# A change to a kernel

A Trainium2 kernel in Tile for eight cores. Each change is traced through the code before it is run; then its result is given, and at the end why.

## The inputs

From the reference program:

~~~python
D_MODEL = 1024
BATCH = 1
SEQ = 256
DEPTH = 2
N_META = 16
EPS = 1e-6
GATE_CLAMP = 1.0 - 1e-6
CONV_DIM = D_MODEL // 2
CONV_K = 31
MLA_HEADS = D_MODEL // 128
Q_RANK = D_MODEL // 4
KV_RANK = D_MODEL // 8
NOPE_DIM = 64
ROPE_DIM = 32
V_DIM = 64
QK_DIM = NOPE_DIM + ROPE_DIM
ROPE_BASE = 10000.0
Q_BLOCK = 128
HGRN_HEADS = D_MODEL // 256
HGRN_DK = 128
HGRN_DV = (D_MODEL // 2) // HGRN_HEADS
HGRN_CHUNK = 64
D_FF = 4 * D_MODEL
N_BRANCH = 3
SPLIT_SIZES = (
    2 * CONV_DIM,
    Q_RANK,
    KV_RANK,
    ROPE_DIM,
    HGRN_HEADS * HGRN_DK,
    HGRN_HEADS * HGRN_DK,
    HGRN_HEADS * HGRN_DV,
    HGRN_HEADS * HGRN_DV,
    N_BRANCH * D_MODEL,
)
SPLIT_POINTS = tuple(int(s) for s in np.cumsum(SPLIT_SIZES)[:-1])
N_IN = int(sum(SPLIT_SIZES))
kernel_name = 'hybrid_conv_mla_hgrn2_block'
_drawn_inputs = setup_float32
def setup_float32(seed: int = 0) -> dict:
    key = jax.random.key(0)
    ks = iter(jax.random.split(key, 32))
    def nrm(shape, scale):
        return jax.random.normal(next(ks), shape, jnp.float32) * scale
    def gain(shape):
        return 1.0 + 0.1 * nrm(shape, 1.0)
    D = D_MODEL
    return {
        'x': nrm((BATCH, SEQ, D), 1.0),
        'meta': nrm((N_META, D), 1.0),
        'norm1_g': gain((DEPTH, D)),
        'w_in': nrm((DEPTH, D, N_IN), D ** -0.5),
        'conv_w': nrm((DEPTH, CONV_K, CONV_DIM), CONV_K ** -0.5),
        'conv_b': nrm((DEPTH, CONV_DIM), 0.02),
        'conv_ln_g': gain((DEPTH, CONV_DIM)),
        'conv_ln_b': nrm((DEPTH, CONV_DIM), 0.02),
        'w_conv_out': nrm((DEPTH, CONV_DIM, D), CONV_DIM ** -0.5),
        'q_a_norm_g': gain((DEPTH, Q_RANK)),
        'w_uq': nrm((DEPTH, Q_RANK, MLA_HEADS * QK_DIM), Q_RANK ** -0.5),
        'kv_a_norm_g': gain((DEPTH, KV_RANK)),
        'w_ukv': nrm((DEPTH, KV_RANK, MLA_HEADS * (NOPE_DIM + V_DIM)), KV_RANK ** -0.5),
        'q_norm_g': gain((DEPTH, QK_DIM)),
        'k_norm_g': gain((DEPTH, QK_DIM)),
        'w_attn_out': nrm((DEPTH, MLA_HEADS * V_DIM, D), (MLA_HEADS * V_DIM) ** -0.5),
        'hgrn_lb_logits': nrm((DEPTH, HGRN_HEADS * HGRN_DK), 1.0),
        'hgrn_norm_g': gain((DEPTH, HGRN_HEADS * HGRN_DV)),
        'w_hgrn_out': nrm((DEPTH, HGRN_HEADS * HGRN_DV, D), (HGRN_HEADS * HGRN_DV) ** -0.5),
        'w_out': nrm((DEPTH, D, D), D ** -0.5),
        'norm2_g': gain((DEPTH, D)),
        'w_ff1': nrm((DEPTH, D, D_FF), D ** -0.5),
        'w_ff2': nrm((DEPTH, D_FF, D), D_FF ** -0.5),
    }
def setup_float32(seed=0):
    import zlib
    import numpy as np
    out = dict(_drawn_inputs(seed))
    spreads = {}
    factors = {'conv_b': 3.347,
     'conv_ln_b': 6.706,
     'q_a_norm_g': 4.802,
     'kv_a_norm_g': 2.855,
     'q_norm_g': 4.829,
     'k_norm_g': 5.112}
    for name, (base, spread) in spreads.items():
        noise = np.random.default_rng([zlib.crc32(name.encode()), seed]).standard_normal(out[name].shape)
        drawn = base * np.exp(spread * noise) if base else spread * noise
        out[name] = jnp.asarray(drawn.astype(out[name].dtype))
    for name, factor in factors.items():
        out[name] = (out[name] * factor).astype(out[name].dtype)
    return out
def setup_inputs():
    return {k: jnp.asarray(v).astype(jnp.bfloat16) for k, v in setup_float32(0).items()}
~~~

## The kernel

This version passes the check below. Parts that the changes do not touch are left out, as marked.

~~~python
# ... lines 1 to 3 stand in the diff
from concourse import mybir
import concourse.bass as bass
A = mybir.AluOpType
AF = mybir.ActivationFunctionType
BF = mybir.dt.bfloat16
F32 = mybir.dt.float32
U8 = mybir.dt.uint8
AX = mybir.AxisListType.X
T = 272
NM = 16
EPS = 1e-6
# ... lines 15 to 17 left out
def input_shard_spec():
    return {
# ... lines 20 to 25 left out
        "w_uq": (None, None, ALL),
        "w_ukv": (None, None, ALL),
        "conv_w": (None, None, ALL),
        "conv_b": (None, ALL),
        "conv_ln_g": (None, ALL),
        "conv_ln_b": (None, ALL),
        "norm2_g": (None, ALL),
        "hgrn_lb_logits": (None, ("core_a", "core_b")),
        "hgrn_norm_g": (None, ALL),
# ... lines 35 to 79 stand in the diff
    G = [list(range(8))]
    V, S, P, PE, SP = nc.vector, nc.scalar, nc.gpsimd, nc.tensor, nc.sync
    es = ExitStack()
    with es:
        pool = es.enter_context(tc.sbuf_pool(name="main", bufs=1))
        wk = es.enter_context(tc.sbuf_pool(name="wk", bufs=1))
        psp = es.enter_context(tc.psum_pool(name="ps", bufs=7))
        pst = es.enter_context(tc.psum_pool(name="pst", bufs=1))
        def sb(name, shape, dt=BF, tag=None):
            if tag:
                return pool.tile(shape, dt, name=name, tag=tag)
            return pool.tile(shape, dt, name=name)
        def wt(name, shape, dt=BF, tag=None):
            if tag:
                return wk.tile([128, T], F32, name=name, tag=tag)
            return wk.tile(shape, dt, name=name)
        def ps(name, shape=(128, 512)):
            return psp.tile([128, 512], F32, name=name, tag="ps")
        def pt(name):
            return pst.tile([128, 1024], BF, name=name, tag="pt")
        pid = SP.partition_id()
        xt = sb("xt", [128, 2, 1024], tag="pffT")
        xm = sb("xm", [16, 1024])
        SP.dma_start(out=xm[:], in_=ins["meta"][:, :])
        SP.dma_start(out=xt[:], in_=ins["x"][0].rearrange("(t p) c -> p t c", p=128))
        cst = {}
        arrs = _consts()
        def load_const(k):
            a = arrs[k]
            h = nc.inline_tensor(a, name="cst_" + k)
            dt = {np.dtype(np.uint8): U8, np.dtype(np.float32): F32}.get(a.dtype, BF)
            t = sb("c_" + k, list(a.shape), dt)
            SP.dma_start(out=t[:], in_=h.ap() if hasattr(h, "ap") and callable(h.ap) else h[:])
            cst[k] = t
        W = [dict(), dict()]
        def wcols(l, key, off, n, eng=SP):
            t = sb(f"{key}{l}", [128, 8, n], tag="w_" + key)
# ... lines 117 to 187 stand in the diff
                return
            for b in range(3):
                wcols(l, f"gate{b}", pid * 128 + 3488 + 1024 * b, 128)
            for k in ("w_conv_out", "w_attn_out", "w_hgrn_out"):
                t = sb(f"{k}{l}", [128, 4, 128], tag="w_" + k)
                src = ins[k][l].rearrange("(r c p) n -> c r p n", r=8, c=4)
                for c in range(4):
                    SP.dma_start(out=t[:, c, :], in_=src[c])
                W[l][k] = t
            if wo is None:
                load_wo(l)
        def load_wo(l):
            t = sb(f"wout{l}", [128, 8, 128], tag="w_wout")
            SP.dma_start(out=t[:], in_=ins["w_out"][l].rearrange("(k p) c -> p k c", p=128))
            W[l]["out"] = t
        def load_ff(l):
            t = sb(f"ff1{l}", [128, 8, 512], tag="w_ff1")
            SP.dma_start(out=t[:], in_=ins["w_ff1"][l].rearrange("(k p) c -> p k c", p=128))
            W[l]["ff1"] = t
            t = sb(f"ff2{l}", [128, 4, 1024], tag="w_ff2")
# ... lines 208 to 217 stand in the diff
        SP.dma_start(out=xom[:], in_=ins["meta"][:, bass.ds(pid * 128, 128)])
# ... lines 219 to 230 stand in the diff
        ocq = const_col("ocq", 96 * EPS / 256, BF)
        onesb = sb("onesb", [128, 128])
        P.memset(onesb[:], 1.0)
        onesf = sb("onesf", [8, 128], F32)
        P.memset(onesf[:], 1.0)
        onesT = sb("onesT", [128, T], F32)
        P.memset(onesT[:], 1.0)
        X = {}
        X["cst", 0] = sb("x_cst0", [16, T], F32)
        for k in ("cv", "at", "hg"):
            X[k, 0] = sb(f"x_{k}0", [128, 4, T])
        X["xa", 0] = sb("x_xa0", [128, 4, T], F32)
        X["mix", 0] = sb("x_mix0", [128, 8, T])
        X["x1", 0] = sb("x_x10", [128, 8, T])
        X["s1", 0] = sb("x_s10", [8, T], F32)
        bufs = list(X.values())
        for k, _ in list(X):
            X[k, 1] = X[k, 0]
        X["ff", 0] = sb("x_ff0", [128, 8, T])
        X["x2", 0] = sb("x_x2", [128, 8, T])
        X["x2l", 0] = sb("x_x2l", [128, 8, T])
        X["s2", 0] = sb("x_s2", [8, T], F32)
        X["ff", 1] = sb("x_ff1", [128, 8, 2, 128])
        X["fin", 1] = sb("x_fin", [128, 2, 8, 128])
        bufs += list(X.values())[16:]
        keys = list(X)
        cc = es.enter_context(tc.collective(replica_groups=G, shared_outs=[b[:] for b in bufs], sems=len(keys)))
        sem = {k: cc.sems[i] for i, k in enumerate(keys)}
        def send(k, src, pat, a2a=False, **sizes):
            kw = dict(rearrange=pat) if a2a else dict(repeat=pat)
            if sizes:
# ... lines 262 to 315 stand in the diff
        V.memset(AmatM[:], 0.0)
        bb = sb("bb", [128, 1 + T], F32)
        V.memset(bb[:, 0:1], 0.0)
        hp = sb("hp", [128, 30 + T])
        V.memset(hp[:], 0.0)
        q8 = sb("q8", [128, T]); k8 = sb("k8", [128, T]); q16 = sb("q16", [128, T]); k16 = sb("k16", [128, T])
        for t in (q8, k8, q16, k16):
            P.memset(t[:], 0.0)
        def rsqrt_bcast(name, src, n, scale, bias):
            l_ = wt(name + "_l", [128, T], F32, "rs_l")
            S.activation(l_[0:n], src, AF.Ln, scale=scale, bias=bias[0:n])
            r_ = wt(name + "_r", [128, T], F32)
            S.activation(r_[0:n], l_[0:n], AF.Exp, scale=-0.5)
            return r_
# ... lines 330 to 344 left out
        S.activation(junk[0:16], xm[:], AF.Square, accum_out=ss[0:16, 0:1])
        S.activation(junk[:], xt[:, 0], AF.Square, accum_out=ss[:, 1:2])
        S.activation(junk[:], xt[:, 1], AF.Square, accum_out=ss[:, 2:3])
        idf = sb("idf", [128, 128], F32)
        V.tensor_copy(idf[:], ident[:])
        pss0 = ps("pss0")
        for j, (t0, n) in enumerate(TILES):
            PE.matmul(pss0[:, t0 : t0 + n], lhsT=ss[0:n, j : j + 1].to_broadcast([n, 128]), rhs=idf[0:n, 0:n], start=True, stop=True)
        xgh = sb("xgh", [128, 8, T])
        xgl = sb("xgl", [128, 8, T], tag="pff0")
        for k in range(8):
            p = psp.tile([128, 1024], BF, name=f"ptx{k}", tag="ps")
# ... lines 357 to 374 stand in the diff
            for i, xx in enumerate((xh, xl)):
                for k in range(8):
                    PE.matmul(pA_[0:64, 0:T], lhsT=w["wa"][:, k], rhs=xx[:, k], start=(i == 0 and k == 0), stop=(i == 1 and k == 7))
            ua = sb(f"ua{l}", [64, T], F32, tag="ua")
            V.tensor_tensor(out=ua[:], in0=pA_[0:64, 0:T], in1=rs[0:64], op=A.mult)
            send(("xa", l), ua[:], "R (c p) f -> S (R p) c f", p=16)
# ... lines 381 to 395 stand in the diff
            bs = bb[:, 0:T].rearrange("p (j e) -> p j e", e=8)[:, :, 0]
            bm = b3[:, :, 3]
            be = b3[:, :, 7]
            d = wt("d", [128, T], F32, "fe")
            V.tensor_tensor(out=d[:].rearrange("p (j e) -> p j e", e=8), in0=b3, in1=bm.unsqueeze(2).to_broadcast([128, 34, 8]), op=A.subtract)
            sm = wt("sm", [128, 2, 34], F32)
            V.tensor_tensor(out=sm[:, 0], in0=bm, in1=bs, op=A.subtract)
            V.tensor_tensor(out=sm[:, 1], in0=be, in1=bm, op=A.subtract)
            E1 = wt("E1", [128, T]); E2 = wt("E2", [128, T])
            S.activation(E1[:], d[:], AF.Exp)
            S.activation(E2[:], d[:], AF.Exp, scale=-1.0)
            em = wt("em", [128, 2, 34], F32)
            S.activation(em[:], sm[:], AF.Exp)
# ... lines 409 to 434 left out
            V.tensor_tensor(out=v4(q8)[:, :, 1], in0=v4(qt)[:, :, 1], in1=emv[:, 0, :, 1].unsqueeze(2).to_broadcast([128, 17, 8]), op=A.mult)
            V.tensor_tensor(out=v4(k8)[:, :, 0], in0=v4(kt)[:, :, 0], in1=emv[:, 1, :, 0].unsqueeze(2).to_broadcast([128, 17, 8]), op=A.mult)
            def v5(t):
                return t[:, 16:T].rearrange("p (c h j e) -> p c h j e", h=2, j=2, e=8)
            for hf_ in range(2):
                V.tensor_tensor(out=v5(q16)[:, :, 1, hf_], in0=v5(qt)[:, :, 1, hf_], in1=f16w[:, 0, :, 1, hf_].unsqueeze(2).to_broadcast([128, 8, 8]), op=A.mult)
                V.tensor_tensor(out=v5(k16)[:, :, 0, hf_], in0=v5(kt)[:, :, 0, hf_], in1=f16w[:, 1, :, 0, hf_].unsqueeze(2).to_broadcast([128, 8, 8]), op=A.mult)
            q32 = wt("q32", [128, T]); k32 = wt("k32", [128, T])
            V.tensor_tensor(out=k32[:].rearrange("p (j e) -> p j e", e=8), in0=kt[:].rearrange("p (j e) -> p j e", e=8), in1=f32_[:, 1].unsqueeze(2).to_broadcast([128, 34, 8]), op=A.mult)
            V.tensor_tensor(out=q32[:].rearrange("p (j e) -> p j e", e=8), in0=qt[:].rearrange("p (j e) -> p j e", e=8), in1=f32_[:, 0].unsqueeze(2).to_broadcast([128, 34, 8]), op=A.mult)
            phi = ps("phi")
            phv = phi[:, 0:384].rearrange("p (t v) -> p t v", t=3)
# ... lines 447 to 485 stand in the diff
            PE.matmul(pm[:, 0:T], lhsT=onesb[:], rhs=sqkv[:], start=True, stop=True)
            rkv = rsqrt_bcast("rkv", pm[:, 0:T], 128, 1.0 / 128, eps)
            ckvn = wt("ckvn", [128, T], F32, "ckvn")
# ... lines 489 to 492 left out
            pk = ps("pk"); pk2 = ps("pk2")
            PE.matmul(pk[0:96, 0:T], lhsT=w["ukv"][:, 0:96], rhs=ckvn[:], start=True, stop=False)
            PE.matmul(pk[0:96, 0:T], lhsT=cst["sel"][:, 0], rhs=xa[:, 3], start=False, stop=True)
            PE.matmul(pk2[0:96, 0:T], lhsT=cst["sel"][:, 1], rhs=xa[:, 3], start=True, stop=True)
            pq = ps("pq"); pq2 = ps("pq2")
            for s_, p_ in ((0, pq), (1, pq2)):
# ... lines 499 to 508 left out
            S.activation(sqk[:], pk[0:96, 0:T], AF.Square)
            sqq = wt("sqq", [96, T])
            S.activation(sqq[:], pq[0:96, 0:T], AF.Square)
            pmk = ps("pmk")
            PE.matmul(pmk[0:96, 0:T], lhsT=onesb[0:96, 0:96], rhs=sqk[:], start=True, stop=True)
            rk = rsqrt_bcast("rk", pmk[0:96, 0:T], 96, 1.0 / 96, eps)
            pqs = ps("pqs")
# ... lines 516 to 518 left out
                PE.matmul(pqs[0:n, i : i + 1], lhsT=sqcq[:, 1, t0 : t0 + n], rhs=ocq[:], start=False, stop=True)
            lq = wt("lq", [128, 3], F32); rq = wt("rq", [128, 3], F32)
            S.activation(lq[:, 1:3], pqs[:, 1:3], AF.Ln, bias=epsq[:])
# ... lines 522 to 527 stand in the diff
                V.tensor_tensor(out=t1[0:96], in0=p1_[0:96, 0:T], in1=w["rt"][:, j, 0], op=A.mult)
                V.tensor_tensor(out=t2[0:96], in0=p2_[0:96, 0:T], in1=w["rt"][:, j, 1], op=A.mult)
                V.tensor_tensor(out=t3[0:96], in0=t1[0:96], in1=t2[0:96], op=A.add)
                fin[nm] = t3
# ... lines 532 to 536 left out
            for i, (t0, n) in enumerate(TILES):
                kn = t0 + n
                psc = ps(f"psc{i}")
                PE.matmul(psc[0:n, 0:kn], lhsT=qf[0:96, t0 : t0 + n], rhs=kf[0:96, 0:kn], start=True, stop=False)
# ... lines 541 to 585 left out
            for a in range(2):
                for j in range(4):
                    if a == 1 and j == 3:
                        continue
                    PE.matmul(pU[j][:, a * 128 : a * 128 + 128], lhsT=kT[32 * j : 32 * j + 32, a + 1], rhs=vv[32 * j : 32 * j + 32, a + 1], start=True, stop=True, tile_position=(32 * j, 0))
            St = wt("St", [128, 8, 128])
            V.tensor_copy(St[:, 0], pUM[:, 0:128])
            for j in range(7):
                V.scalar_tensor_tensor(out=St[:, j + 1], in0=St[:, j], scalar=a32[:, j : j + 1], in1=pU[j % 4][:, (j // 4) * 128 : (j // 4) * 128 + 128], op0=A.mult, op1=A.add)
            pO = ps("pO")
            PE.matmul(pO[:, 0:16], lhsT=vv[0:16, 0], rhs=AmatM[:], start=True, stop=False)
            for a in range(2):
                t0 = TILES[a + 1][0]
                PE.matmul(pO[:, t0 : t0 + 128], lhsT=vv[:, a + 1], rhs=Amat[:, a], start=False, stop=False)
            for j in range(8):
                PE.matmul(pO[:, 16 + 32 * j : 48 + 32 * j], lhsT=St[:, j], rhs=q32[:, 16 + 32 * j : 48 + 32 * j], start=False, stop=(j == 7))
            sqo = wt("sqo", [128, T])
# ... lines 603 to 642 stand in the diff
                py = ps(f"py{b}")
# ... lines 644 to 650 stand in the diff
            mix = sb(f"mix{l}", [128, T], tag="mix")
            V.tensor_tensor(out=mix[:], in0=s01[:], in1=gy[2][:], op=A.add)
            send(("mix", l), mix[:], "R p f -> S p R f")
            if l == 0:
                load_win(1)
                load_mid(1, False)
# ... lines 657 to 663 stand in the diff
            emit_stat(("s1", l), x1, f"st1{l}")
            hid = wt("hid", [128, 4, T])
            for m in range(4):
                p1 = ps(f"pff{m}")
                mm8(p1[:, 0:T], w["ff1"], slice(m * 128, m * 128 + 128), X["x1", l])
                if m % 2:
                    rl = wt("rl", [128, T], F32, "fe")
                    S.activation(rl[:], p1[:, 0:T], AF.Relu)
                    S.activation(hid[:, m], rl[:], AF.Square)
                else:
                    rl = wt("rl", [128, T], F32, "ff")
                    V.tensor_scalar(out=rl[:], in0=p1[:, 0:T], scalar1=0.0, scalar2=None, op0=A.max)
                    V.tensor_tensor(out=hid[:, m], in0=rl[:], in1=rl[:], op=A.mult)
            if l == 0:
# ... lines 678 to 689 left out
                pm2 = ps("pm2")
                PE.matmul(pm2[:, 0:T], lhsT=onesf[:], rhs=X["s1", l][:], start=True, stop=True)
                l2 = wt("l2", [128, T], F32, "fa"); r2 = wt("r2", [128, T], F32, "fb")
                S.activation(l2[:], pm2[:, 0:T], AF.Ln, scale=1.0 / 1024, bias=eps[:])
                S.activation(r2[:], l2[:], AF.Exp, scale=-1.0)
                psu = ps("psu")
                for r in range(8):
                    PE.matmul(psu[:, 0:T], lhsT=ident[:], rhs=X["ff", 0][:, r], start=(r == 0), stop=(r == 7))
                t5 = wt("t5", [128, T], F32, "fd")
                V.tensor_tensor(out=t5[:], in0=psu[:, 0:T], in1=r2[:], op=A.mult)
                x2 = sb("xres2", [128, T], F32)
                V.tensor_tensor(out=x2[:], in0=t5[:], in1=x1[:], op=A.add)
# ... lines 702 to 711 stand in the diff
                for hf_ in range(2):
                    p2 = ps(f"pT{j}{hf_}")
                    for m in range(4):
                        PE.matmul(p2[:], lhsT=hid[:, m, 16 + j * 128 : 144 + j * 128], rhs=w["ff2"][:, m, hf_ * 512 : hf_ * 512 + 512], start=(m == 0), stop=(m == 3))
                    src = p2[:].rearrange("p (s c) -> p s c", c=128)
                    if hf_:
                        S.activation(pff[:, 4:8, j], src, AF.Copy)
                    else:
                        V.tensor_copy(pff[:, 0:4, j], src)
            send(("ff", 1), pff[:], "R p S t c -> S p R t c", a2a=True)
            pm2 = ps("pm2")
            for j in range(2):
                PE.matmul(pm2[:, j : j + 1], lhsT=X["s1", l][:, 16 + j * 128 : 144 + j * 128], rhs=onesf[:, 0:1], start=True, stop=True)
# ... lines 725 to 743 left out
        def emit_stat(key, xf, nm):
            sq = wt("sq_st", [128, T])
            S.activation(sq[:], xf[:], AF.Square)
            pss = ps("pss")
            PE.matmul(pss[0:1, 0:T], lhsT=onesb[:, 0:1], rhs=sq[:], start=True, stop=True)
            st = sb(nm, [1, T], F32, tag="st")
            S.activation(st[:], pss[0:1, 0:T], AF.Copy)
            send(key, st[:], "R p f -> S (R p) f")
        x2 = layer(0, h, xres, xgh, xgl, rs)
# ... lines 753 to 759 left out
~~~

## The check

Each version is built for the chip and then run in the instruction-level simulator with its race detector on. The run must end, and the outputs must be finite and agree with the reference within bounds. A version can fail by a data race, a semaphore race, a deadlock, NaN or inf, wrong values, a read of memory that it has not written, or a refusal by the build. The simulator fills memory that was never written with NaN and refuses most reads of bytes that still belong to an earlier tile. Tile gives a tile its slot at its first write; tiles of one tag take their slots in the order in which the code first writes them, while other ready work may be reordered; a deadlock over slots is found when the kernel is built. The race detector takes semaphore waits and drains, with what follows from them, as order. Queue order serves between TensorE's matmuls and transposes, except in the row-tile case below; on another engine it does not order a compute instruction's write after an earlier compute instruction's read, whatever the distance. It also counts as data races, when nothing orders them, two engines on one PSUM bank and 32-partition quadrant, reads included; two matmuls from different row tiles of one tiling mode into one bank and quadrant; and two Pool instructions in which different Q7 cores both read or both write the same 16 partitions, the cores being counted from each operand's start partition. A wait on an engine's compute instruction covers its earlier compute instructions. Most reads of SBUF or PSUM bytes last written under another tensor's name are refused, padding included.

## Change 1, to the kernel above

~~~diff
--- before.py
+++ after.py
@@ -1,3 +1,4 @@
+import math
 import numpy as np
 import ml_dtypes
 from contextlib import ExitStack
@@ -35,45 +36,46 @@
     }
 def _consts():
     bf = ml_dtypes.bfloat16
-    c = {}
-    c["ident"] = np.eye(128).astype(bf)
-    half = 16
-    pos = np.arange(T, dtype=np.float64)
-    inv = 10000.0 ** (-np.arange(half) / half)
-    ang = pos[:, None] * inv[None]
-    cosE = np.ones((96, T))
-    sinE = np.zeros((96, T))
-    cosE[64:80] = cosE[80:96] = np.cos(ang).T
-    sinE[64:80] = sinE[80:96] = np.sin(ang).T
-    for i in range(16):
-        sinE[64 + i] *= -1
-    c["cs"] = np.stack([cosE, sinE], 1).astype(np.float32)
-    sel = np.zeros((128, 2, 96), np.float32)
-    for i in range(32):
-        src = (i // 4) * 16 + i % 4
-        sel[src, 0, 64 + i] = 1
-        sel[src, 1, 64 + (i + 16) % 32] = 1
-    c["sel"] = sel
     q = np.arange(128)
-    c["cmask"] = np.where(q[None, :] <= q[:, None], 0.0, -1e30).astype(bf)
+    ident = np.eye(128)
+    cmask = np.where(q[None, :] <= q[:, None], 0.0, -1e30)
+    e2 = np.zeros((128, 64))
+    e2[q, q % 64] = 1
+    s2 = np.zeros((128, 4))
+    s2[:64, 0] = 1
+    s2[:64, 3] = 1
     s, t = q[:, None], q[None, :]
     m8 = (s // 8 == t // 8) & (s <= t)
     m16 = (s // 16 == t // 16) & (s // 8 < t // 8)
     m32 = (s // 32 == t // 32) & (s // 16 < t // 16)
     m = np.stack([m8, m16, m32], 1)
-    c["hm"] = np.repeat(m[:, :, None, :], 2, axis=2).astype(np.uint8)
-    e2 = np.zeros((128, 64))
-    e2[np.arange(128), np.arange(128) % 64] = 1
-    c["e2"] = e2.astype(bf)
-    cs = np.zeros((16, 2, 64), np.float32)
-    cs[0::2, 0] = 1.0 / 512
-    cs[1::2, 1] = 1.0 / 512
-    c["csel"] = cs
-    s2 = np.zeros((64, 2, 2))
-    s2[:, 0, 0] = 1
-    s2[:, 1, 1] = 1
-    c["s2"] = s2.astype(bf)
-    return c
+    hm = np.repeat(m[:, :, None, :], 2, axis=2).astype(np.uint8)
+    half = 16
+    pos = np.arange(T, dtype=np.float64)
+    inv = 10000.0 ** (-np.arange(half) / half)
+    ang = pos[:, None] * inv[None]
+    fp = np.zeros((128, 2 * T + 192 + 128 + 96), np.float32)
+    fp[:96, 0:T] = 1
+    fp[64:80, 0:T] = fp[80:96, 0:T] = np.cos(ang).T
+    fp[64:80, T : 2 * T] = -np.sin(ang).T
+    fp[80:96, T : 2 * T] = np.sin(ang).T
+    o = 2 * T
+    for i in range(32):
+        src = (i // 4) * 16 + i % 4
+        fp[src, o + 64 + i] = 1
+        fp[src, o + 96 + 64 + (i + 16) % 32] = 1
+    o += 192
+    fp[0:16:2, o : o + 64] = 1.0 / 512
+    fp[1:16:2, o + 64 : o + 128] = 1.0 / 512
+    o += 128
+    for i in range(32):
+        fp[64 + (i + 16) % 32, o + 64 + i] = 1
+    return {
+        "ident": ident.astype(bf),
+        "bfp": np.concatenate([cmask, e2, s2], 1).astype(bf),
+        "hm": hm,
+        "fp": fp,
+    }
 def kernel(tc, ins, outs):
     nc = tc.nc
     out = outs[0]
@@ -117,71 +119,71 @@
             eng.dma_start(out=t[:], in_=ins["w_in"][l, :, off if isinstance(off, slice) else bass.ds(off, n)].rearrange("(k p) c -> p k c", p=128))
             W[l][key] = t
         hh = pid // 2
-        rows = sb("rows", [64, 128])
-        V.memset(rows[:], 0.0)
+        rowsA = sb("rowsA", [16, 128])
+        rowsB = sb("rowsB", [32, 128])
+        V.memset(rowsB[:], 0.0)
+        cwr = sb("cwr", [16, 2, 2, 64])
+        V.memset(cwr[:], 0.0)
+        wa = sb("wa", [128, 8, 64])
+        V.memset(wa[:, :, 48:64], 0.0)
+        uqT = sb("uqT", [128, 2, 2, 96], F32)
+        V.memset(uqT[:], 0.0)
+        ukvT = sb("ukvT", [128, 192], F32)
+        V.memset(ukvT[:], 0.0)
         load_const("ident")
+        SP.dma_start(out=rowsA[:], in_=ins["norm1_g"].rearrange("l (k p) -> (l k) p", p=128))
         ri = {}
         nrow = [0]
-        def row(key, ap, n):
+        def rows2(key, ap, n, m=1):
             r = nrow[0]
-            SP.dma_start(out=rows[r : r + 1, 0:n], in_=ap)
-            ri[key] = r
-            nrow[0] += 1
-        ri["g1_0"] = 0
-        SP.dma_start(out=rows[0:8, :], in_=ins["norm1_g"][0].rearrange("(k p) -> k p", p=128))
-        nrow[0] = 8
+            SP.dma_start(out=rowsB[r : r + 2 * m, 0:n], in_=ap)
+            for l in range(2):
+                for j in range(m):
+                    ri[f"{key}{j if m > 1 else ''}_{l}"] = r + m * l + j
+            nrow[0] += 2 * m
+        def wcols2(l, key, t, dst, off):
+            SP.dma_start(out=dst, in_=ins["w_in"][l, :, off].rearrange("(k p) c -> p k c", p=128))
+            W[l][key] = t
         def load_win(l):
-            t = sb(f"wa{l}", [128, 8, 64], tag="w_wa")
-            P.memset(t[:], 0.0)
-            for o, off, n in ((0, 1024, 32), (32, 1280, 16), (48, 1408, 4)):
-                SP.dma_start(out=t[:, :, o : o + n], in_=ins["w_in"][l, :, bass.ds(pid * n + off, n)].rearrange("(k p) c -> p k c", p=128))
-            W[l]["wa"] = t
+            ds = bass.ds
+            for o, off, n in ((0, 1024, 16), (16, 1152, 16), (32, 1280, 16), (48, 1408, 4)):
+                wcols2(l, "wa", wa, wa[:, :, o : o + n], ds(pid * n + off, n))
             wcols(l, "hf", hh * 128 + 1952, 128)
+            t = sb(f"cv{l}", [128, 8, 2, 2, 64], tag="w_cv")
+            for j in (1, 0):
+                wcols2(l, "cv", t, t[:, :, j, 0], ds(pid * 64 + 512 * j, 64))
+            if l == 0:
+                load_small()
             wcols(l, "hq", hh * 128 + 1440, 128)
             t = sb(f"hi{l}", [128, 8, 128], tag="w_hi")
-            SP.dma_start(out=t[:, :, 0:64], in_=ins["w_in"][l, :, bass.ds(pid * 64 + 2464, 64)].rearrange("(k p) c -> p k c", p=128))
-            SP.dma_start(out=t[:, :, 64:128], in_=ins["w_in"][l, :, bass.ds((hh * 4 + 1 - pid) * 64 + 2464, 64)].rearrange("(k p) c -> p k c", p=128))
-            W[l]["hi"] = t
-            t = sb(f"cv{l}", [128, 8, 2, 2, 64], tag="w_cv")
-            for j in range(2):
-                SP.dma_start(out=t[:, :, j, 0], in_=ins["w_in"][l, :, bass.ds(pid * 64 + 512 * j, 64)].rearrange("(k p) c -> p k c", p=128))
-            W[l]["cv"] = t
+            wcols2(l, "hi", t, t[:, :, 0:64], ds(pid * 64 + 2464, 64))
+            wcols2(l, "hi", t, t[:, :, 64:128], ds((hh * 4 + 1 - pid) * 64 + 2464, 64))
             wcols(l, "hg", pid * 64 + 2976, 64)
-        def load_small(l):
-            row(f"g2_{l}", ins["norm2_g"][l : l + 1, :], 128)
-            if l == 1:
-                row("g1_1", ins["norm1_g"][1:2, bass.ds(pid * 128, 128)], 128)
-            for j in range(2):
-                row(f"qa{j}_{l}", ins["q_a_norm_g"][l : l + 1].rearrange("o (r c p) -> c o r p", r=8, c=2)[j], 128)
-            row(f"kva_{l}", ins["kv_a_norm_g"][l : l + 1, :], 128)
-            row(f"qn_{l}", ins["q_norm_g"][l : l + 1, :], 96)
-            row(f"kn_{l}", ins["k_norm_g"][l : l + 1, :], 96)
-            for nm in ("q", "k"):
-                g_ = ins[f"{nm}_norm_g"]
-                r = nrow[0]
-                SP.dma_start(out=rows[r : r + 1, 64:80], in_=g_[l : l + 1, 80:96])
-                SP.dma_start(out=rows[r : r + 1, 80:96], in_=g_[l : l + 1, 64:80])
-                ri[f"{nm}s_{l}"] = r
-                nrow[0] += 1
-            row(f"cb_{l}", ins["conv_b"][l : l + 1, :], 64)
-            row(f"lng_{l}", ins["conv_ln_g"][l : l + 1, :], 64)
-            row(f"lnb_{l}", ins["conv_ln_b"][l : l + 1, :], 64)
-            row(f"hgn_{l}", ins["hgrn_norm_g"][l : l + 1, :], 64)
-            row(f"lb_{l}", ins["hgrn_lb_logits"][l : l + 1, :], 128)
-            cw = sb(f"cwr{l}", [16, 128])
-            V.memset(cw[:], 0.0)
-            cwf = ins["conv_w"][l].flatten()
-            SP.dma_start(out=cw[0:15, :], in_=cwf[0 : 15 * 128].rearrange("(i c) -> i c", c=128))
-            SP.dma_start(out=cw[15:16, 0:64], in_=cwf[15 * 128 : 15 * 128 + 64].rearrange("(i c) -> i c", c=64))
-            W[l]["cwr"] = cw
-            t = sb(f"wuq{l}", [128, 2, 96])
-            uqv = ins["w_uq"][l].rearrange("(r c p) n -> c r p n", r=8, c=2)
-            for c in range(2):
-                SP.dma_start(out=t[:, c, :], in_=uqv[c])
-            W[l]["uq"] = t
-            t = sb(f"wukv{l}", [128, 128])
-            SP.dma_start(out=t[:], in_=ins["w_ukv"][l])
-            W[l]["ukv"] = t
+        def load_small():
+            SP.dma_start(out=cwr[:, :, 0, :], in_=ins["conv_w"][:, 0:31:2, :].rearrange("l i c -> i l c"))
+            SP.dma_start(out=cwr[0:15, :, 1, :], in_=ins["conv_w"][:, 1:31:2, :].rearrange("l i c -> i l c"))
+            load_const("bfp")
+            rows2("cb", ins["conv_b"][:, :], 64)
+            rows2("qn", ins["q_norm_g"][:, :], 96)
+            rows2("kn", ins["k_norm_g"][:, :], 96)
+            rows2("qa", ins["q_a_norm_g"].rearrange("l (k p) -> (l k) p", p=128), 128, 2)
+            rows2("kva", ins["kv_a_norm_g"][:, :], 128)
+            rows2("lng", ins["conv_ln_g"][:, :], 64)
+            rows2("lnb", ins["conv_ln_b"][:, :], 64)
+            rows2("hgn", ins["hgrn_norm_g"][:, :], 64)
+            rows2("lb", ins["hgrn_lb_logits"][:, :], 128)
+            rows2("g2", ins["norm2_g"][:, :], 128)
+            ri["g1_1"] = nrow[0]
+            SP.dma_start(out=rowsB[nrow[0] : nrow[0] + 1, :], in_=ins["norm1_g"][1:2, bass.ds(pid * 128, 128)])
+            nrow[0] += 1
+            t = sb("wuq", [128, 4, 96])
+            SP.dma_start(out=t[:], in_=ins["w_uq"].rearrange("l (k p) c -> p (l k) c", p=128))
+            W[0]["uq"], W[1]["uq"] = t[:, 0:2], t[:, 2:4]
+            t = sb("wukv", [128, 2, 128])
+            SP.dma_start(out=t[:], in_=ins["w_ukv"].rearrange("l p c -> p l c"))
+            W[0]["ukv"], W[1]["ukv"] = t[:, 0], t[:, 1]
+            load_const("fp")
+            load_const("hm")
         def load_mid(l, wo=None):
             if wo:
                 load_wo(l)
@@ -208,10 +210,6 @@
             SP.dma_start(out=t[:], in_=ins["w_ff2"][l].rearrange("(k p) c -> p k c", p=128))
             W[l]["ff2"] = t
         load_win(0)
-        load_small(0)
-        load_small(1)
-        for k in ("cs", "sel", "cmask", "hm", "e2", "csel", "s2"):
-            load_const(k)
         xo = sb("xo", [128, 2, 128])
         xom = sb("xom", [16, 128])
         SP.dma_start(out=xo[:], in_=ins["x"][0, :, bass.ds(pid * 128, 128)].rearrange("(t p) c -> p t c", p=128))
@@ -219,12 +217,30 @@
         load_mid(0)
         load_ff(0)
         ident = cst["ident"]
+        bfp, fpk = cst["bfp"], cst["fp"]
+        cst["cmask"], cst["e2"] = bfp[:, 0:128], bfp[:, 128:192]
+        cst["s2"] = bfp[0:64, 192:196].rearrange("p (a b) -> p a b", a=2)
+        cst["cs"] = fpk[0:96, 0 : 2 * T].rearrange("p (a t) -> p a t", a=2)
+        cst["sel"] = fpk[:, 2 * T : 2 * T + 192].rearrange("p (a t) -> p a t", a=2)
+        cst["csel"] = fpk[0:16, 2 * T + 192 : 2 * T + 320].rearrange("p (a t) -> p a t", a=2)
+        swp = fpk[0:96, 2 * T + 320 : 2 * T + 416]
         def const_col(name, v, dt=F32):
             t = sb(name, [128, 1], dt)
             P.memset(t[:], v)
             return t
         eps = const_col("eps", EPS)
-        eps4 = const_col("eps4", 4 * EPS)
+        c64 = const_col("c64", 2.0**-64)
+        n64 = const_col("n64", -64 * math.log(2.0))
+        S.preload_act_table_set("natural_log_exp_and_others")
+        def sigm(dst, src, nm, n=128, tag=None):
+            e = wt(nm + "E", [128, T], F32, tag or "sgE")
+            if len(dst.shape) == 3:
+                ev = e[0:n, 0 : dst.shape[1] * dst.shape[2]].rearrange("p (a b) -> p a b", a=dst.shape[1])
+            else:
+                ev = e[0:n, 0 : dst.shape[1]]
+            S.activation(ev, src, AF.Exp, scale=-1.0)
+            S.activation(ev, ev, AF.Ln, scale=2.0**-64, bias=c64[0:n])
+            S.activation(dst, ev, AF.Exp, scale=-1.0, bias=n64[0:n])
         epsq = const_col("epsq", 96 * EPS * EPS)
         one = const_col("one", 1.0)
         o96 = const_col("o96", 1.0, BF)
@@ -262,54 +278,57 @@
                 kw["sizes"] = sizes
             inc = cc.remote_dma_broadcast_einops(X[k][:], src, remote_sem=sem[k], **kw)
             cc.wait_inc(sem[k], inc, acquire=[X[k][:]])
-        nrows = nrow[0]
-        pr = pt("prow")
-        PE.transpose(pr[:, 0:64], rows[:, :], ident[0:64, 0:64])
-        cols = sb("cols", [128, 64], F32)
-        V.tensor_copy(cols[:], pr[:, 0:64])
+        pr = pt("prowA")
+        PE.transpose(pr[:, 0:16], rowsA[:, :], ident[0:16, 0:16])
+        colsA = sb("colsA", [128, 16], F32)
+        V.tensor_copy(colsA[:], pr[:, 0:16])
+        cols = sb("cols", [128, 32], F32)
+        swc = sb("swc", [96, 4], F32)
+        def load_cols():
+            pr = pt("prowB")
+            PE.transpose(pr[:, 0:32], rowsB[:, :], ident[0:32, 0:32])
+            V.tensor_copy(cols[:], pr[:, 0:32])
+            r = ri["qn_0"]
+            pw_ = ps("pswc")
+            PE.matmul(pw_[0:96, 0:4], lhsT=swp, rhs=cols[0:96, r : r + 4], start=True, stop=True)
+            V.tensor_copy(swc[:], pw_[0:96, 0:4])
         def col(key, n=128):
             return cols[0:n, ri[key] : ri[key] + 1]
+        rtT = sb("rtT", [96, 2, 2, T], F32)
+        cdT = sb("cdT", [128, 16, 64])
         def prep(l):
             w = W[l]
             P.tensor_copy(w["cv"][:, :, :, 1, :], w["cv"][:, :, :, 0, :])
             p = pt(f"pcw{l}")
-            PE.transpose(p[:, 0:16], w["cwr"][:, :], ident[0:16, 0:16])
+            PE.transpose(p[:, 0:16], cwr[:, l].rearrange("p a b -> p (a b)"), ident[0:16, 0:16])
             cwT = sb(f"cwT{l}", [128, 16])
             V.tensor_copy(cwT[:], p[:, 0:16])
-            cd = sb(f"cd{l}", [128, 16, 64], tag="cd")
-            V.tensor_tensor(out=cd[:], in0=cst["e2"][:].unsqueeze(1).to_broadcast([128, 16, 64]),
+            V.tensor_tensor(out=cdT[:], in0=cst["e2"].unsqueeze(1).to_broadcast([128, 16, 64]),
                             in1=cwT[:].unsqueeze(2).to_broadcast([128, 16, 64]), op=A.mult)
-            w["cd"] = cd
-            uq = sb(f"uqs{l}", [128, 2, 2, 96], F32, tag="uqs")
-            P.memset(uq[:], 0.0)
+            w["cd"] = cdT
             for j in range(2):
                 g_ = col(f"qa{j}_{l}")
-                V.tensor_scalar(out=uq[:, j, 0], in0=w["uq"][:, j], scalar1=g_, scalar2=None, op0=A.mult)
-                V.tensor_scalar(out=uq[:, j, 1, 64:80], in0=w["uq"][:, j, 80:96], scalar1=g_, scalar2=None, op0=A.mult)
-                V.tensor_scalar(out=uq[:, j, 1, 80:96], in0=w["uq"][:, j, 64:80], scalar1=g_, scalar2=None, op0=A.mult)
-            w["uq"] = uq
-            ukv = sb(f"ukvs{l}", [128, 192], F32, tag="ukvs")
-            P.memset(ukv[:], 0.0)
-            V.tensor_scalar(out=ukv[:, 0:64], in0=w["ukv"][:, 0:64], scalar1=col(f"kva_{l}"), scalar2=None, op0=A.mult)
-            V.tensor_scalar(out=ukv[:, 96:160], in0=w["ukv"][:, 64:128], scalar1=col(f"kva_{l}"), scalar2=None, op0=A.mult)
-            w["ukv"] = ukv
-            rt = sb(f"rt{l}", [96, 2, 2, T], F32, tag="rt")
+                V.tensor_scalar(out=uqT[:, j, 0], in0=w["uq"][:, j], scalar1=g_, scalar2=None, op0=A.mult)
+                V.tensor_scalar(out=uqT[:, j, 1, 64:80], in0=w["uq"][:, j, 80:96], scalar1=g_, scalar2=None, op0=A.mult)
+                V.tensor_scalar(out=uqT[:, j, 1, 80:96], in0=w["uq"][:, j, 64:80], scalar1=g_, scalar2=None, op0=A.mult)
+            w["uq"] = uqT
+            V.tensor_scalar(out=ukvT[:, 0:64], in0=w["ukv"][:, 0:64], scalar1=col(f"kva_{l}"), scalar2=None, op0=A.mult)
+            V.tensor_scalar(out=ukvT[:, 96:160], in0=w["ukv"][:, 64:128], scalar1=col(f"kva_{l}"), scalar2=None, op0=A.mult)
+            w["ukv"] = ukvT
             for j, nm in enumerate(("q", "k")):
-                V.tensor_scalar(out=rt[:, j, 0], in0=cst["cs"][:, 0], scalar1=col(f"{nm}n_{l}", 96), scalar2=None, op0=A.mult)
-                V.tensor_scalar(out=rt[:, j, 1], in0=cst["cs"][:, 1], scalar1=col(f"{nm}s_{l}", 96), scalar2=None, op0=A.mult)
-            w["rt"] = rt
-            c = sb(f"kc{l}", [128, 2], F32)
+                V.tensor_scalar(out=rtT[:, j, 0], in0=cst["cs"][:, 0], scalar1=col(f"{nm}n_{l}", 96), scalar2=None, op0=A.mult)
+                P.tensor_scalar(out=rtT[:, j, 1], in0=cst["cs"][:, 1], scalar1=swc[:, 2 * j + l : 2 * j + l + 1], scalar2=None, op0=A.mult)
+            w["rt"] = rtT
             if l == 0:
-                V.memset(c[:, 0:1], 0.5)
-                V.memset(c[:, 1:2], -0.5)
+                w["kb"] = n64
             else:
                 d = sb("lbd", [128, 1], F32)
                 V.tensor_tensor(out=d[:], in0=col("lb_1"), in1=col("lb_0"), op=A.subtract)
-                th = sb("lbt", [128, 1], F32)
-                S.activation(th[:], d[:], AF.Tanh, scale=0.5)
-                V.tensor_scalar(out=c[:, 0:1], in0=th[:], scalar1=-0.25, scalar2=0.25, op0=A.mult, op1=A.add)
-                V.tensor_scalar(out=c[:, 1:2], in0=th[:], scalar1=0.25, scalar2=-0.25, op0=A.mult, op1=A.add)
-            w["kc"] = c
+                S.activation(d[:], d[:], AF.Exp)
+                S.activation(d[:], d[:], AF.Ln, scale=2.0**-64, bias=c64[:])
+                c = sb("kb1", [128, 1], F32)
+                V.tensor_scalar(out=c[:], in0=d[:], scalar1=-1.0, scalar2=-128 * math.log(2.0), op0=A.mult, op1=A.add)
+                w["kb"] = c
         Amat = sb("Amat", [128, 2, 128])
         AmatM = sb("AmatM", [16, 16])
         V.memset(Amat[:], 0.0)
@@ -357,18 +376,22 @@
             PE.transpose(p[:, 0:16], xm[:, k * 128 : k * 128 + 128], ident[0:16, 0:16])
             for j in range(2):
                 PE.transpose(p[:, 16 + j * 128 : 144 + j * 128], xt[:, j, k * 128 : k * 128 + 128], ident[:])
-            g = cols[:, k : k + 1]
-            S.activation(xgh[:, k], p[:, 0:T], AF.Copy, scale=g)
+            g = colsA[:, k : k + 1]
+            if k % 2:
+                S.activation(xgh[:, k], p[:, 0:T], AF.Copy, scale=g)
+            else:
+                P.tensor_scalar(out=xgh[:, k], in0=p[:, 0:T], scalar1=g, scalar2=None, op0=A.mult)
             V.scalar_tensor_tensor(out=xgl[:, k], in0=p[:, 0:T], scalar=g, in1=xgh[:, k], op0=A.mult, op1=A.subtract)
         rs = make_rs(pss0, "0")
         make_h(h, xgh, rs)
+        load_cols()
+        prep(0)
         xres = sb("xres0", [128, T], F32)
         p = pt("pxo")
         PE.transpose(p[:, 0:16], xom[:], ident[0:16, 0:16])
         for j in range(2):
             PE.transpose(p[:, 16 + j * 128 : 144 + j * 128], xo[:, j], ident[:])
         V.tensor_copy(xres[:], p[:, 0:T])
-        prep(0)
         def layer(l, h, xres, xh, xl, rs):
             w = W[l]
             pA_ = ps("pA_")
@@ -381,15 +404,37 @@
             xa = X["xa", l]
             pf = ps("pf")
             mm8(pf[:, 0:T], w["hf"], slice(0, 128), h)
-            thf = wt("thf", [128, T], F32, "fa")
-            S.activation(thf[:], pf[:, 0:T], AF.Tanh, scale=0.5)
             kk = wt("kk", [128, T], F32, "fd")
-            V.tensor_scalar(out=kk[:], in0=thf[:], scalar1=w["kc"][:, 1:2], scalar2=w["kc"][:, 0:1], op0=A.mult, op1=A.add)
+            ef = wt("ef", [128, T], F32, "fa")
+            S.activation(ef[:], pf[:, 0:T], AF.Exp)
+            S.activation(ef[:], ef[:], AF.Ln, scale=2.0**-64, bias=c64[:])
+            S.activation(kk[:], ef[:], AF.Exp, scale=-1.0, bias=w["kb"][:])
             kcl = wt("kcl", [128, T], F32, "fb")
             V.tensor_scalar(out=kcl[:], in0=kk[:], scalar1=CLAMP, scalar2=None, op0=A.min)
             lf = wt("lf", [128, T], F32, "fc")
             S.activation(lf[:], kcl[:], AF.Ln, scale=-1.0, bias=one[:])
             V.tensor_tensor_scan(out=bb[:, 1 : 1 + T], data0=onesT[:], data1=lf[:], initial=0.0, op0=A.mult, op1=A.add)
+            pa = ps("pa"); pg = ps("pg")
+            for j, p_ in ((1, pg), (0, pa)):
+                for k in range(8):
+                    PE.matmul(p_[:, 0:T], lhsT=w["cv"][:, k, j].rearrange("p a b -> p (a b)"), rhs=h[:, k], start=(k == 0), stop=(k == 7))
+            thg = wt("thg", [128, T], F32, "fg")
+            sigm(thg[:], pg[:, 0:T], "thg")
+            V.tensor_tensor(out=hp[0:64, 30 : 30 + T], in0=thg[0:64], in1=pa[0:64, 0:T], op=A.mult)
+            V.tensor_tensor(out=hp[64:128, 29 : 29 + T], in0=thg[64:128], in1=pa[64:128, 0:T], op=A.mult)
+            pc = ps("pc")
+            for i in range(16):
+                PE.matmul(pc[0:64, 0:T], lhsT=w["cd"][:, i], rhs=hp[:, 2 * i : 2 * i + T], start=(i == 0), stop=(i == 15))
+            yc = wt("yc", [64, T])
+            S.activation(yc[:], pc[0:64, 0:T], AF.Identity, bias=col(f"cb_{l}", 64))
+            ysq = wt("ysq", [64, T])
+            V.tensor_tensor(out=ysq[:], in0=yc[:], in1=yc[:], op=A.mult)
+            pcs = ps("pcs")
+            PE.matmul(pcs[0:2, 0:T], lhsT=cst["s2"][:, 0], rhs=yc[:], start=True, stop=False)
+            PE.matmul(pcs[0:2, 0:T], lhsT=cst["s2"][:, 1], rhs=ysq[:], start=False, stop=True)
+            cstat = sb(f"cstat{l}", [2, T], F32, tag="cstat")
+            V.tensor_copy(cstat[:], pcs[0:2, 0:T])
+            send(("cst", l), cstat[:], "R p f -> S (R p) f")
             phq = ps("phq")
             mm8(phq[:, 0:T], w["hq"], slice(0, 128), h)
             b3 = bb[:, 1 : 1 + T].rearrange("p (j e) -> p j e", e=8)
@@ -447,39 +492,22 @@
             for i, (t0, n) in enumerate(TILES):
                 for k in range(8):
                     PE.matmul(phv[0:n, i, :], lhsT=h[:, k, t0 : t0 + n], rhs=w["hi"][:, k, :], start=(k == 0), stop=(k == 7))
-            thv = wt("thv", [128, 3, 128], F32)
+            thv = sb(f"thv{l}", [128, 3, 128], F32, tag="thv")
             vv = wt("vv", [128, 3, 128])
-            S.activation(thv[:, 1:3], phv[:, 1:3], AF.Tanh, scale=0.5)
-            S.activation(thv[0:16, 0], phv[0:16, 0], AF.Tanh, scale=0.5)
-            V.scalar_tensor_tensor(out=vv[:, 1:3], in0=thv[:, 1:3], scalar=1.0, in1=phv[:, 1:3], op0=A.add, op1=A.mult)
-            V.scalar_tensor_tensor(out=vv[0:16, 0], in0=thv[0:16, 0], scalar=1.0, in1=phv[0:16, 0], op0=A.add, op1=A.mult)
-            pa = ps("pa"); pg = ps("pg")
-            for j, p_ in ((1, pg), (0, pa)):
-                for k in range(8):
-                    PE.matmul(p_[:, 0:T], lhsT=w["cv"][:, k, j].rearrange("p a b -> p (a b)"), rhs=h[:, k], start=(k == 0), stop=(k == 7))
-            thg = wt("thg", [128, T], F32, "fg")
-            S.activation(thg[:], pg[:, 0:T], AF.Tanh, scale=0.5)
-            V.scalar_tensor_tensor(out=hp[0:64, 30 : 30 + T], in0=thg[0:64], scalar=1.0, in1=pa[0:64, 0:T], op0=A.add, op1=A.mult)
-            V.scalar_tensor_tensor(out=hp[64:128, 29 : 29 + T], in0=thg[64:128], scalar=1.0, in1=pa[64:128, 0:T], op0=A.add, op1=A.mult)
-            pc = ps("pc")
-            for i in range(16):
-                PE.matmul(pc[0:64, 0:T], lhsT=w["cd"][:, i], rhs=hp[:, 2 * i : 2 * i + T], start=(i == 0), stop=(i == 15))
-            yc = wt("yc", [64, T])
-            S.activation(yc[:], pc[0:64, 0:T], AF.Identity, scale=0.5, bias=col(f"cb_{l}", 64))
-            ysq = wt("ysq", [64, T])
-            V.tensor_tensor(out=ysq[:], in0=yc[:], in1=yc[:], op=A.mult)
-            pcs = ps("pcs")
-            PE.matmul(pcs[0:2, 0:T], lhsT=cst["s2"][:, 0], rhs=yc[:], start=True, stop=False)
-            PE.matmul(pcs[0:2, 0:T], lhsT=cst["s2"][:, 1], rhs=ysq[:], start=False, stop=True)
-            cstat = sb(f"cstat{l}", [2, T], F32, tag="cstat")
-            V.tensor_copy(cstat[:], pcs[0:2, 0:T])
-            send(("cst", l), cstat[:], "R p f -> S (R p) f")
+            S.activation(thv[:, 1:3], phv[:, 1:3], AF.Exp, scale=-1.0)
+            S.activation(thv[0:16, 0], phv[0:16, 0], AF.Exp, scale=-1.0)
+            S.activation(thv[:, 1:3], thv[:, 1:3], AF.Ln, scale=2.0**-64, bias=c64[:])
+            S.activation(thv[0:16, 0], thv[0:16, 0], AF.Ln, scale=2.0**-64, bias=c64[0:16])
+            S.activation(thv[:, 1:3], thv[:, 1:3], AF.Exp, scale=-1.0, bias=n64[:])
+            S.activation(thv[0:16, 0], thv[0:16, 0], AF.Exp, scale=-1.0, bias=n64[0:16])
+            V.tensor_tensor(out=vv[:, 1:3], in0=thv[:, 1:3], in1=phv[:, 1:3], op=A.mult)
+            V.tensor_tensor(out=vv[0:16, 0], in0=thv[0:16, 0], in1=phv[0:16, 0], op=A.mult)
             phg = ps("phg")
             mm8(phg[0:64, 0:T], w["hg"], slice(0, 64), h)
             tho = wt("tho", [64, T], F32)
-            S.activation(tho[:], phg[0:64, 0:T], AF.Tanh, scale=0.5)
+            sigm(tho[:], phg[0:64, 0:T], "tho", 64, "sgE2")
             sg = wt("sg", [64, T], F32)
-            V.scalar_tensor_tensor(out=sg[:], in0=tho[:], scalar=1.0, in1=phg[0:64, 0:T], op0=A.add, op1=A.mult)
+            V.tensor_tensor(out=sg[:], in0=tho[:], in1=phg[0:64, 0:T], op=A.mult)
             sqkv = wt("sqkv", [128, T])
             S.activation(sqkv[:], xa[:, 2], AF.Square)
             pm = ps("pmkv")
@@ -522,6 +550,26 @@
             S.activation(lq[0:16, 0:1], pqs[0:16, 0:1], AF.Ln, bias=epsq[0:16])
             S.activation(rq[:, 1:3], lq[:, 1:3], AF.Exp, scale=-0.5)
             S.activation(rq[0:16, 0:1], lq[0:16, 0:1], AF.Exp, scale=-0.5)
+            pmn = ps("pmn"); pex = ps("pex")
+            PE.matmul(pmn[0:64, 0:T], lhsT=cst["csel"][:, 0], rhs=X["cst", l][:], start=True, stop=True)
+            PE.matmul(pex[0:64, 0:T], lhsT=cst["csel"][:, 1], rhs=X["cst", l][:], start=True, stop=True)
+            msq = wt("msq", [64, T], F32, "fa")
+            S.activation(msq[0:64], pmn[0:64, 0:T], AF.Square)
+            xc = wt("xc", [64, T], F32, "fc")
+            V.tensor_tensor(out=xc[0:64], in0=yc[:], in1=pmn[0:64, 0:T], op=A.subtract)
+            var = wt("var", [64, T], F32, "fb")
+            V.tensor_tensor(out=var[0:64], in0=pex[0:64, 0:T], in1=msq[0:64], op=A.subtract)
+            V.tensor_scalar(out=var[0:64], in0=var[0:64], scalar1=0.0, scalar2=None, op0=A.max)
+            rc = rsqrt_bcast("rc", var[0:64], 64, 1.0, eps)
+            xn = wt("xn", [64, T], F32, "fd")
+            V.tensor_tensor(out=xn[0:64], in0=xc[0:64], in1=rc[0:64], op=A.mult)
+            zc = wt("zc", [64, T], F32, "fe")
+            V.tensor_scalar(out=zc[0:64], in0=xn[0:64], scalar1=col(f"lng_{l}", 64), scalar2=col(f"lnb_{l}", 64), op0=A.mult, op1=A.add)
+            thc = wt("thc", [64, T], F32, "ff")
+            sigm(thc[0:64], zc[0:64], "thc", 64)
+            ya = sb(f"ya{l}", [64, T], tag="ya")
+            V.tensor_tensor(out=ya[:], in0=thc[0:64], in1=zc[0:64], op=A.mult)
+            send(("cv", l), ya[:], "R (c p) f -> S (R p) c f", p=16)
             fin = {}
             for j, nm, p1_, p2_ in ((1, "k", pk, pk2), (0, "q", pq, pq2)):
                 t1 = wt("t1" + nm, [96, T], F32, "t1"); t2 = wt("t2" + nm, [96, T], F32, "t2"); t3 = wt("t3" + nm, [96, T], F32, "t3" + nm)
@@ -603,40 +651,18 @@
             S.activation(sqo[:], pO[:, 0:T], AF.Square)
             pmo = ps("pmo")
             PE.matmul(pmo[0:64, 0:T], lhsT=onesb[:, 0:64], rhs=sqo[:], start=True, stop=True)
-            ro = rsqrt_bcast("ro", pmo[0:64, 0:T], 64, 1.0 / 128, eps4)
+            ro = rsqrt_bcast("ro", pmo[0:64, 0:T], 64, 1.0 / 128, eps)
             og = wt("og", [64, T], F32)
             V.scalar_tensor_tensor(out=og[:], in0=pO[0:64, 0:T], scalar=col(f"hgn_{l}", 64), in1=sg[:], op0=A.mult, op1=A.mult)
             yh = sb(f"yh{l}", [64, T], tag="yh")
-            V.scalar_tensor_tensor(out=yh[:], in0=og[:], scalar=0.5, in1=ro[0:64], op0=A.mult, op1=A.mult)
+            V.tensor_tensor(out=yh[:], in0=og[:], in1=ro[0:64], op=A.mult)
             send(("hg", l), yh[:], "R (c p) f -> S (R p) c f", p=16)
-            pmn = ps("pmn"); pex = ps("pex")
-            PE.matmul(pmn[0:64, 0:T], lhsT=cst["csel"][:, 0], rhs=X["cst", l][:], start=True, stop=True)
-            PE.matmul(pex[0:64, 0:T], lhsT=cst["csel"][:, 1], rhs=X["cst", l][:], start=True, stop=True)
-            msq = wt("msq", [64, T], F32, "fa")
-            S.activation(msq[0:64], pmn[0:64, 0:T], AF.Square)
-            xc = wt("xc", [64, T], F32, "fc")
-            V.tensor_tensor(out=xc[0:64], in0=yc[:], in1=pmn[0:64, 0:T], op=A.subtract)
-            var = wt("var", [64, T], F32, "fb")
-            V.tensor_tensor(out=var[0:64], in0=pex[0:64, 0:T], in1=msq[0:64], op=A.subtract)
-            V.tensor_scalar(out=var[0:64], in0=var[0:64], scalar1=0.0, scalar2=None, op0=A.max)
-            rc = rsqrt_bcast("rc", var[0:64], 64, 1.0, eps)
-            xn = wt("xn", [64, T], F32, "fd")
-            V.tensor_tensor(out=xn[0:64], in0=xc[0:64], in1=rc[0:64], op=A.mult)
-            zc = wt("zc", [64, T], F32, "fe")
-            V.tensor_scalar(out=zc[0:64], in0=xn[0:64], scalar1=col(f"lng_{l}", 64), scalar2=col(f"lnb_{l}", 64), op0=A.mult, op1=A.add)
-            thc = wt("thc", [64, T], F32, "ff")
-            S.activation(thc[0:64], zc[0:64], AF.Tanh, scale=0.5)
-            ya = sb(f"ya{l}", [64, T], tag="ya")
-            zh = wt("zh", [64, T], F32, "fg")
-            V.tensor_scalar(out=zh[0:64], in0=zc[0:64], scalar1=0.5, scalar2=None, op0=A.mult)
-            V.scalar_tensor_tensor(out=ya[:], in0=thc[0:64], scalar=1.0, in1=zh[0:64], op0=A.add, op1=A.mult)
-            send(("cv", l), ya[:], "R (c p) f -> S (R p) c f", p=16)
             thG = []
             for b in range(3):
                 pgt = ps(f"pgt{b}")
                 mm8(pgt[:, 0:T], w[f"gate{b}"], slice(0, 128), h)
                 tg = wt(f"tg{b}", [128, T])
-                S.activation(tg[:], pgt[:, 0:T], AF.Tanh, scale=0.5)
+                sigm(tg[:], pgt[:, 0:T], f"tg{b}", 128, "sgE" + str(b))
                 thG.append(tg)
             gy = []
             for b, (wn, xn_) in enumerate((("w_conv_out", "cv"), ("w_attn_out", "at"), ("w_hgrn_out", "hg"))):
@@ -644,7 +670,7 @@
                 for c in range(4):
                     PE.matmul(py[:, 0:T], lhsT=w[wn][:, c], rhs=X[xn_, l][:, c], start=(c == 0), stop=(c == 3))
                 t_ = wt(f"gy{b}", [128, T], F32, "f" + "abc"[b])
-                V.scalar_tensor_tensor(out=t_[:], in0=thG[b][:], scalar=1.0, in1=py[:, 0:T], op0=A.add, op1=A.mult)
+                V.tensor_tensor(out=t_[:], in0=thG[b][:], in1=py[:, 0:T], op=A.mult)
                 gy.append(t_)
             s01 = wt("s01", [128, T], F32, "fd")
             V.tensor_tensor(out=s01[:], in0=gy[0][:], in1=gy[1][:], op=A.add)
@@ -657,7 +683,7 @@
             pw = ps("pw")
             mm8(pw[:, 0:T], w["out"], slice(0, 128), X["mix", l])
             x1 = sb(f"xres1_{l}", [128, T], F32)
-            V.scalar_tensor_tensor(out=x1[:], in0=pw[:, 0:T], scalar=0.5, in1=xres[:], op0=A.mult, op1=A.add)
+            V.tensor_tensor(out=x1[:], in0=pw[:, 0:T], in1=xres[:], op=A.add)
             x1g = sb(f"x1g{l}", [128, T], tag="x1g")
             V.tensor_scalar(out=x1g[:], in0=x1[:], scalar1=col(f"g2_{l}"), scalar2=None, op0=A.mult)
             send(("x1", l), x1g[:], "R p f -> S p R f")
@@ -702,10 +728,10 @@
                 x2g = sb("x2g", [128, T])
                 V.tensor_scalar(out=x2g[:], in0=x2[:], scalar1=col("g1_1"), scalar2=None, op0=A.mult)
                 send(("x2", 0), x2g[:], "R p f -> S p R f")
+                emit_stat(("s2", 0), x2, "st2")
                 x2l = sb("x2l", [128, T])
                 V.scalar_tensor_tensor(out=x2l[:], in0=x2[:], scalar=col("g1_1"), in1=x2g[:], op0=A.mult, op1=A.subtract)
                 send(("x2l", 0), x2l[:], "R p f -> S p R f")
-                emit_stat(("s2", 0), x2, "st2")
                 return x2
             pff = sb("pffT", [128, 8, 2, 128], tag="pffT")
             for j in range(2):
~~~

### Trace

1. The hunks, in the diff's order.
 - Import of `math`.
 - `_consts` is repacked into `ident`, `bfp` [128,196] bf16, `hm` uint8 and `fp` [128, 960] fp32.
 - `rows` splits into `rowsA` [16,128] and `rowsB` [32,128]. `cwr`, `wa`, `uqT` and `ukvT` become single tiles, memset once.
 - The loads are merged into `rows2`, `wcols2` and `load_small`; the `load_const` loop goes.
 - Views are cut from `bfp` and `fp`; `c64`, `n64`, a table preload and `sigm` are added.
 - `cols` splits into `colsA` and `cols`/`swc`, filled by `load_cols`; `prep` writes `rtT`, `cdT`, `uqT`, `ukvT`.
 - The `xgh` evacuation alternates between ScalarE and `P`; `load_cols()` and `prep(0)` move up.
 - In `layer`, Tanh becomes Exp/Ln/Exp, the conv block moves before `phq`, and the conv LN block moves before the `fin` loop.
 - The 0.5 factors are removed in `yh`, `gy` and `x1`; `emit_stat` for `s2` moves before `x2l`.

2. Constants: does the `fp` width match its views? 2*272 + 192 + 128 + 96 = 960. `cs` is 0:544, `sel` 544:736, `csel` 736:864, `swp` 864:960. The last slice is `2 * T + 320 : 2 * T + 416` = 864:960, and the writer's offset is 544+192+128 = 864. In `bfp`, 128+64+4 = 196, and `s2` takes 192:196 over rows 0:64. Columns 0 and 3 are set, so `s2[:,0]` = (1,0) and `s2[:,1]` = (0,1), as before. The values agree.

3. Sign of the sine: the old code negated rows 64 to 79. The new one writes `-np.sin(ang).T` to 64:80 and plus to 80:96, with zeros elsewhere. The cosine block is 1 in rows 0:64 and cos in 64:96. These agree too.

4. Rows: `rows2` counts cb 0-1, qn 2-3, kn 4-5, qa 6-9 (m=2, index r + 2l + j), kva 10-11, lng 12-13, lnb 14-15, hgn 16-17, lb 18-19, g2 20-21, g1_1 at 22. That makes 23 rows of 32, and the rest are zero from `V.memset(rowsB[:], 0.0)`. In `qa`, "l (k p) -> (l k) p" gives rows l0k0, l0k1, l1k0, l1k1, which match the indices. `load_cols` takes `cols[0:96, 2:6]`, that is qn_0, qn_1, kn_0, kn_1. `swc` column `2 * j + l` gives q at 0,1 and k at 2,3. The matmul with `swp` puts source row 64+(i+16)%32 on output row 64+i, which is the swap. Rows 0:64 of `swc` are zero against a zero sine.

5. Does `wa` lose its zeros? Slices 0:16, 16:32, 32:48 and 48:52 are loaded; 52:64 stays zero from `V.memset(wa[:, :, 48:64], 0.0)`. The old 0:32 slice came from column 1024 + pid*32. The new one takes 16 from 1024 and 16 from 1152 per core: Q_RANK is 256, so 1024:1280 is q and 1152 is its second half. Does `uq` follow the new order? The old view "(r c p) -> c r p" with r=8, c=2 put row r*32 + c*16 + p at partition r*16+p of chunk c. The new "(k p)" puts row k*128 + p there. Core r now sends q rows r*16..+16 and 128 + r*16..+16, so chunk c holds row c*128 + r*16 + p. `q_a_norm_g` changes the same way, so the permutation is consistent.

6. `cwr`: even taps 0,2,...,30 are 16 rows in `[:, :, 0, :]`, odd taps 15 rows in `[0:15, :, 1, :]`; row 15 of the odd half is zero. The old flat layout of 128 columns per pair of taps is the same. `cwr[:, l]` flattened is [16,128], as the transpose needs.

7. New operands in `prep`: `P.tensor_scalar(out=rtT[:, j, 1], in0=cst["cs"][:, 1], scalar1=swc[...])` reads SBUF fp32 and writes SBUF fp32. `swc` itself is filled out of PSUM by `V.tensor_copy`, so GpSimd touches only SBUF here.

8. The `xgh` loop, k = 0..7. The tile is `p = psp.tile([128, 1024], BF, name=f"ptx{k}", tag="ps")`, and `psp = es.enter_context(tc.psum_pool(name="ps", bufs=7))`, so `p` lies in PSUM. TensorE transposes write `p[:, 0:272]`.
 - k=0: `k % 2` is 0, so the else branch runs: `P.tensor_scalar(out=xgh[:, k], in0=p[:, 0:T], scalar1=g, scalar2=None, op0=A.mult)`.
 - k=1: `S.activation(xgh[:, k], p[:, 0:T], AF.Copy, scale=g)`, with PSUM input on ScalarE.
 - k=4 takes the P branch again; k=7, the last, is ScalarE.
 Which engine is `P`? `V, S, P, PE, SP = nc.vector, nc.scalar, nc.gpsimd, nc.tensor, nc.sync` binds it to GpSimd explicitly; it is not `nc.any`, so no other engine can be picked. The Trainium skill's PSUM page states that GpSimd can neither read nor write PSUM, and that any GpSimd op with a PSUM operand fails the back end's verifier ("GPSIMD Instructions cannot access PSUM"). Four instructions, k = 0, 2, 4, 6, have such an operand. No copy to SBUF stands between the transposes and this read.

9. Can anything hide that? The loop is plain Python under no condition, and `xgh` is read by `make_h` and `layer`, so the instructions are live. The old line was `S.activation` for every k, which is legal on PSUM.

10. The remaining places, briefly. In `sigm`, exp(-x), then ln(2^-64 e + 2^-64), then exp(-ln - 64 ln 2) gives 1/(1+e^-x); `n64` holds -64 ln 2, and ln's bias `c64` holds 2^-64. For `kk`, exp(+f) yields 1 - sigmoid, matching the Tanh form with 0.5 and -0.5. For l=1, `kb` = -ln((1+e^d)·2^-64) - 128 ln 2 = -ln(1+e^d) - 64 ln 2, which adds the factor 1/(1+e^d), equal to the old 0.25-weighted product. The halves removed from `yc`, `yh`, `gy` and `x1` match sigmoid in place of 1+tanh, and `eps4` becomes `eps` since `pO` halves.

11. `prep(1)` overwrites the single tiles `uqT`, `rtT` and `cdT`; its call is not printed, but Tile orders these writes after layer 0's reads. `W[1]["uq"]` is a separate slice `t[:, 2:4]`, so nothing there is lost.

12. Weighing. The arithmetic and layouts traced agree with the old ones. The GpSimd read of `ptx0`, `ptx2`, `ptx4` and `ptx6` in PSUM is certain on every schedule and is met while the kernel is built, before any simulation. The forecast is a refusal by the build over that operand.

Verdict before the run: the build refuses it (chance of passing: 3 in 100).

### Result

The version was refused by the build.

~~~text
ValueError: I-276 (InstTensorScalarPtr): ins[0], tensor 'ptx0_272', is in PSUM, which the Pool engine (nc.gpsimd) cannot read or write, and the compiler refuses it. Issue this instruction on nc.vector or nc.scalar, or give it a tensor in SBUF
~~~

## Trying a fix

Step 8 found this. The message's `ptx0_272` is the `psp` tile `p` of k = 0, and `ins[0]` is `in0=p[:, 0:T]` of the `P.tensor_scalar` into `xgh[:, k]`. Moving that line to VectorE mends all four even k and keeps them off ScalarE.

~~~diff
--- before.py
+++ after.py
@@ -381,5 +381,5 @@
                 S.activation(xgh[:, k], p[:, 0:T], AF.Copy, scale=g)
             else:
-                P.tensor_scalar(out=xgh[:, k], in0=p[:, 0:T], scalar1=g, scalar2=None, op0=A.mult)
+                V.tensor_scalar(out=xgh[:, k], in0=p[:, 0:T], scalar1=g, scalar2=None, op0=A.mult)
             V.scalar_tensor_tensor(out=xgl[:, k], in0=p[:, 0:T], scalar=g, in1=xgh[:, k], op0=A.mult, op1=A.subtract)
         rs = make_rs(pss0, "0")
~~~

VectorE may read PSUM, and the scalar column and output lie in SBUF, so the refusal should go; Tile orders the write of `xgh` before the `xgl` instruction that reads it. No tile or slot is added. The other printed Pool instructions of the change use SBUF only. The refusal hid everything later: the SBUF total, the moved blocks' slot order and the left-out uses of the new views. The printed lines show no fault there, so a pass is likelier. Chance of passing: 82 in 100.

The patched version passed the check.

The pass confirms that the operand in PSUM was the fault, and bears out the forecast's hope that the refusal hid no second one in what the check covers; the patched version was not run on a chip. The patch cures the fault. It gives up the change's use of GpSimd for the even k, while the split off ScalarE stays. No other printed line needs the same mending.

## Why change 1 failed

The deciding rule is in the message and in the Trainium skill's PSUM page alike: GpSimd can neither read nor write PSUM, and the compiler refuses an operation that tries. Before the change every k was evacuated by `S.activation`, and ScalarE may read PSUM. VectorE may too, and the `V.scalar_tensor_tensor` that follows already reads the same `p` there, with one tensor input from PSUM.

On a chip. The build refuses this version, so no program exists and nothing reaches a chip.

The trace in hindsight. The forecast of a refusal was right, and by the true cause. Step 8 decided it.

Step 1, "The 0.5 factors are removed in `yh`, `gy` and `x1`", is false for `gy`. Its old line had `scalar=1.0` with `op0=A.add`; the half for it stood in `x1`. Step 10 names `gy` among the halves removed as well, and is false there for the same reason. Step 1's "`load_cols()` and `prep(0)` move up" holds for `prep(0)` only: `load_cols` is new, and the transpose into `cols` that it takes over moves down, behind `make_h`.

Step 11 rests on a call of `prep(1)` that is not printed. The patched version differs only in one engine name, so its pass settles the doubts on packing, row indices, permutation and sigmoid arithmetic for these inputs, within the check's bounds.

To carry over. When a change puts any instruction with operands on `nc.gpsimd`, trace each operand to its pool: one PSUM operand, input or output, is enough for the build to refuse it.
